# A change to a kernel

A Trainium2 kernel in raw Bass. Each change is traced through the code before it is run; then its result is given, and at the end why.

## The inputs

From the reference program:

~~~python
D_MODEL = 1024
BATCH = 1
SEQ = 256
DEPTH = 1
ATT_Q_HEADS = 8
ATT_KV_HEADS = 2
ATT_HEAD_DIM = 64
WINDOW = 128
ATT_BLOCK = 128
GLA_HEADS = 4
GLA_DK = 64
GLA_DV = 128
GLA_GATE_RANK = 16
GLA_GATE_NORMALIZER = 16.0
GLA_CHUNK = 64
N_EXPERTS = 32
TOP_K = 4
D_EXPERT = 1024
SWIGLU_LIMIT = 7.0
SWIGLU_ALPHA = 1.702
MOE_BLOCK = 128
NORM_EPS = 1e-6
ATT_WIDTH = ATT_Q_HEADS * ATT_HEAD_DIM
ATT_KV_WIDTH = ATT_KV_HEADS * ATT_HEAD_DIM
GLA_K_WIDTH = GLA_HEADS * GLA_DK
GLA_V_WIDTH = GLA_HEADS * GLA_DV
MIX_WIDTH = ATT_WIDTH + GLA_V_WIDTH
IN_SPLITS = (ATT_WIDTH, ATT_KV_WIDTH, ATT_KV_WIDTH, GLA_K_WIDTH, GLA_K_WIDTH, GLA_V_WIDTH, GLA_V_WIDTH, GLA_GATE_RANK)
IN_WIDTH = 2 * ATT_WIDTH + 2 * ATT_KV_WIDTH + 2 * GLA_K_WIDTH + 2 * GLA_V_WIDTH + GLA_GATE_RANK - ATT_WIDTH
D_FF = 2816
A_HEADS = 8
A_HEAD_DIM = 64
A_WIDTH = A_HEADS * A_HEAD_DIM
MOBA_BLOCK = 256
MOBA_TOPK = 3
Q_CHUNK = 64
G_GROUPS = 8
G_CHUNK = 128
G_WIDTH = 512
G_GROUP_DIM = G_WIDTH // G_GROUPS
def setup_inputs(seed=0):
    out = dict(first_inputs(seed))
    for name, value in second_inputs(seed + 1).items():
        if name != "x":
            out[name + "_2"] = value
    return out
def setup_inputs(seed=0):
    import zlib
    import numpy as np
    out = dict(_drawn_inputs(seed))
    spreads = {}
    factors = {'g_post_mix': 4.626,
     'g_post_ffn': 8.0,
     'g_gla_norm': 2.715,
     'sinks': 4.359,
     'b_router': 3.606,
     'b_mlp1': 7.807,
     'b_mlp2': 8.0,
     'ffn1_norm_2': 2.792,
     'mix_norm_2': 2.812,
     'gmlp_ln_g_2': 8.0,
     'gmlp_ln_b_2': 45.82,
     'gmlp_b_s_2': 3.798,
     'b_gate_2': 8.0,
     'ffn2_norm_2': 3.149}
    for name, (base, spread) in spreads.items():
        noise = np.random.default_rng([zlib.crc32(name.encode()), seed]).standard_normal(out[name].shape)
        drawn = base * np.exp(spread * noise) if base else spread * noise
        out[name] = __import__('jax').numpy.asarray(drawn.astype(out[name].dtype))
    for name, factor in factors.items():
        out[name] = (out[name] * factor).astype(out[name].dtype)
    return out
~~~

## The kernel

This version passes the check below. Parts that the changes do not touch are left out, as marked.

~~~python
from contextlib import ExitStack
import concourse.bass as bass
from concourse import mybir
F32 = mybir.dt.float32
F32R = mybir.dt.float32r
U32 = mybir.dt.uint32
I32 = mybir.dt.int32
ALU = mybir.AluOpType
ACT = mybir.ActivationFunctionType
AX = mybir.AxisListType
P = 128
S = 256
D = 1024
TT = S // P
KC = D // P
HALF = 512
EPS = 1e-6
NEG = -1e30
QH, KVH, HD = 8, 2, 64
GH, DK, DV, RANK = 4, 64, 128, 16
CH = 64
NCH = S // CH
E, TOPK = 32, 4
CAP = 64
MAXB = S // CAP
MAXOVER = S * TOPK // CAP
LIMIT, ALPHA = 7.0, 1.702
GATE_NORM = 16.0
FF = 2816
FB = FF // 256
GW, GG = 512, 8
SLOTS = 12
RAW, PAIRS = 4, 3
N_ADA = 6 * 4
N_MIX1 = N_ADA + 10 + 4
N_MOE = 12
C_MOE = N_MIX1
C_FFN1 = C_MOE + N_MOE * E
C_MIX2 = C_FFN1 + 3 * FB
C_FFN2 = C_MIX2 + 26
N_FFN = 3 * FB
def build(nc, a, out):
    ctx = ExitStack()
    with ctx:
        sb = lambda name, shape, dt=F32: ctx.enter_context(nc.sbuf_tensor(name, shape, dt))
        sem = lambda name: ctx.enter_context(nc.semaphore(name))
        PS = ctx.enter_context(nc.psum_tensor("PS", [P, 8, HALF], F32))
        X = sb("X", [P, TT, D])
        H = sb("H", [P, TT, D])
        HT = sb("HT", [P, KC, S])
        mod = sb("mod", [P, 6, D])
        gains = sb("gains", [P, 4, D])
        ss = sb("ss", [P, TT])
# ... lines 54 to 58 left out
        before = sb("before", [P, P])
# ... lines 60 to 67 left out
        with ExitStack() as first_block:
            ring = first_block.enter_context(nc.sbuf_tensor("ring", [P, SLOTS, 2048], F32))
            scr = first_block.enter_context(nc.sbuf_tensor("scr", [P, 9440], F32))
# ... lines 71 to 77 left out
        def cut(*shape, at, parts=P, of=None):
            n = 1
            for x in shape:
                n *= x
            v = (scr if of is None else of)[0:parts, at:at + n]
            if len(shape) == 1:
                return v
            names = "abcd"[:len(shape)]
            return v.rearrange(f"p ({' '.join(names)}) -> p {' '.join(names)}",
                               **{c: x for c, x in zip(names[1:], shape[1:])})
# ... lines 88 to 116 left out
        st = cut(3, 2, DV, at=7632)
# ... lines 118 to 121 left out
        PT = cut(2, HALF, at=6608)
# ... lines 123 to 147 left out
        G = cut(TT, E, at=392)
        Sel = cut(TT, E, at=456)
        oh = cut(TT, TOPK, E, at=520)
        rk = cut(TT, E, at=776)
        GT = cut(S, at=840)[0:E, :]
# ... lines 153 to 170 left out
        ys = gains[:, 0, 0:HALF]
# ... lines 172 to 175 left out
        weights_used = sem("weights_used")
        over_landed = [sem(f"over_landed{s}") for s in range(SLOTS)]
        over_used = sem("over_used")
# ... lines 179 to 189 left out
        x_ver = sem("x_ver")
        sq_ready = sem("sq_ready")
        var_ready = sem("var_ready")
        std_ready = sem("std_ready")
# ... lines 194 to 207 left out
        r_pe, r_dve, r_act = sem("r_pe"), sem("r_dve"), sem("r_act")
# ... lines 209 to 225 left out
                self.xs = sem(tag + "xs")
# ... lines 227 to 233 left out
                self.ys = sem(tag + "ys")
# ... lines 235 to 246 left out
        def landing(n):
            if n < C_FFN1:
                return landed[n % SLOTS], 16 * (n // SLOTS + 1)
            return landed2[(n - C_FFN1) % RAW], 16 * ((n - C_FFN1) // RAW + 1)
        two_rows = lambda w, j, c0=0: (slot_k2, w[:, 2 * j:2 * j + 2, c0:c0 + D])
        columns = lambda w, c0, n=256: (slot_k8, w[:, :, c0:c0 + n])
        def chunks_mix1():
            ada = lambda m: [two_rows(w_ada, j, m * D) for j in range(4)]
            win = [columns(w_in, 256 * c) for c in range(5)] + [columns(w_in, 2304, RANK)] + \
                [columns(w_in, 256 * c) for c in range(5, 9)]
            return ada(0) + ada(1) + win + ada(2) + ada(3) + ada(4) + ada(5) + \
                [two_rows(w_out, j) for j in range(4)]
        C_IN1, C_OUT1 = 8, N_MIX1 - 4
        ADA_CHUNK = (0, 4, 18, 22, 26, 30)
        ADA_BANKS = ((1, 2), (3, 5), (3, 2), (3, 2), (3, 2), (3, 0))
        def chunks_mix2():
            w_in2, w_g, w_o = kp(a["w_in_2"][0]), kp(a["w_gate_2"][0]), kp(a["w_out_2"][0])
            wa, wg = kp(a["w_branch_attn_2"][0]), kp(a["w_branch_gmlp_2"][0])
            gates = [(slot_k4, w_g[:, 4 * j:4 * j + 4, s * HALF:(s + 1) * HALF]) for s in range(4) for j in range(2)]
            return [columns(w_in2, 256 * c) for c in range(10)] + gates + \
                [two_rows(w, j) for w in (wa, wg) for j in range(2)] + [two_rows(w_o, j) for j in range(4)]
        C_GATE2, C_BR2, C_OUT2 = C_MIX2 + 10, C_MIX2 + 18, C_MIX2 + 22
        FFN_LOOPS, FFN_UNROLL = (FB - 1) // 4, 4
        FFN_TAIL = range(1 + FFN_LOOPS * FFN_UNROLL, FB)
# ... lines 271 to 274 left out
        def _(sp):
            def load(n, chunk):
                view, src = chunk
                if n >= C_FFN1:
                    sp.wait_ge(lo_ready, n - C_FFN1 + 1)
                elif n >= SLOTS:
                    sp.wait_ge(weights_used, n - SLOTS + 1)
                sp.dma_start(view(n)[:, :, 0:src.shape[2]], src).then_inc(landing(n)[0], 16)
            for n, c in enumerate(chunks_mix1()):
                load(n, c)
            def expert_chunk(e, j):
                if j < 8:
                    half, k = j // 4, j % 4
                    src = a["w_mlp1"][0, bass.ds(e, 1), 2 * k * P:(2 * k + 2) * P, half * D:(half + 1) * D]
                else:
                    k = j - 8
                    src = a["w_mlp2"][0, bass.ds(e, 1), 2 * k * P:(2 * k + 2) * P, :]
                return src.rearrange("e (k p) n -> p (e k) n", p=P)
            with sp.Fori(0, E) as e:
                for j in range(N_MOE):
                    n = C_MOE + j
                    sp.wait_ge(weights_used, e * N_MOE + (n - SLOTS + 1))
                    sp.dma_start(slot_k2(n), expert_chunk(e, j)).then_inc(landed[n % SLOTS], 16)
            sp.wait_ge(r_dve, R_LIST)
            n_over = sp.value_load(listi[0:1, 32:33], min_val=0, max_val=MAXOVER)
            with sp.If(n_over > 0):
                sp.wait_ge(weights_used, C_FFN1)
                sp.sem_inc(over_used, SLOTS)
                with sp.Fori(0, n_over) as i:
                    e = sp.value_load(listi[0:1, bass.ds(i, 1)], min_val=0, max_val=E - 1)
                    for j in range(N_MOE):
                        n = C_MOE + j
                        sp.wait_ge(over_used, i * N_MOE + (j + 1))
                        sp.dma_start(slot_k2(n), expert_chunk(e, j)).then_inc(over_landed[n % SLOTS], 16)
                sp.wait_ge(acc_done, 1)
            def ffn(c0, wg, wu, wd):
                def put(n, dst, src, i):
                    need = n - C_FFN1 + 1
                    sp.wait_ge(lo_ready, need if i is None else i * (3 * FFN_UNROLL) + need)
                    sp.dma_start(dst(n), src).then_inc(landing(n)[0], 16)
                def gate_up(b, i=None):
                    at = b * 256 if i is None else i * (256 * FFN_UNROLL) + b * 256
                    put(gate_chunk(c0, b), slot_k8, kp(wg)[:, :, bass.ds(at, 256)], i)
                    put(up_chunk(c0, b), slot_k8, kp(wu)[:, :, bass.ds(at, 256)], i)
                def down(b, i=None):
                    at = b * 256 if i is None else i * (256 * FFN_UNROLL) + b * 256
                    put(down_chunk(c0, b), slot_k2, kp(wd[bass.ds(at, 256), :]), i)
                gate_up(0)
                with sp.Fori(0, FFN_LOOPS) as i:
                    for b in range(1, 1 + FFN_UNROLL):
                        gate_up(b, i)
                        down(b - 1, i)
                for b in FFN_TAIL:
                    gate_up(b)
                    down(b - 1)
                down(FB - 1)
            sp.wait_ge(weights_used, C_FFN1)
            sp.sem_inc(lo_ready, RAW)
            ffn(C_FFN1, a["ffn1_w_gate_2"][0], a["ffn1_w_up_2"][0], a["ffn1_w_down_2"][0])
# ... lines 334 to 336 left out
            for t in range(TT):
                sp.wait_ge(x_ver, 5 * TT + t + 1)
                sp.dma_start(out[0, t * P:(t + 1) * P, :], H[:, t, :]).then_inc(stored, 16)
            sp.wait_ge(stored, 16 * TT)
        @block.gpsimd
        def _(pool):
            steps = [0]
            def step(ins):
                ins.then_inc(consts, 1)
                steps[0] += 1
# ... lines 347 to 361 left out
            def select(t, pattern, op, fill, base, cm):
                step(pool.affine_select(out=t, in_=t, compare_op=op, fill=fill, base=base,
                                        pattern=pattern, channel_multiplier=cm))
# ... lines 365 to 391 left out
            pool.dma_start(wsr, a["gmlp_w_s_2"][0].rearrange("g i j -> i g j")).then_inc(load_mix2, 16)
            pool.dma_start(bgate, row(a["b_gate_2"][0])).then_inc(load_mix2, 16)
            pool.dma_start(lng, row(a["gmlp_ln_g_2"][0])).then_inc(load_mix2, 16)
            pool.dma_start(lnb, row(a["gmlp_ln_b_2"][0])).then_inc(load_mix2, 16)
            pool.dma_start(bsT, a["gmlp_b_s_2"][0].rearrange("g i -> i g"),
                           allow_slow_non_contiguous=True).then_inc(load_mix2, 16)
            pool.wait_ge(load_mix2, 5 * 16)
            pool.affine_select(out=wsr, in_=wsr, compare_op=ALU.is_ge, fill=0.0, base=0,
                               pattern=[[0, GG], [-1, P]], channel_multiplier=1).then_inc(m2_pool, 1)
            pool.wait_ge(x_ver, 3 * TT)
            for m, g in ((3, "ffn2_norm_2"), (0, "final_norm_2")):
                src = a[g][0] if m == 3 else a[g]
                pool.dma_start(gains[:, m, :], row(src)).then_inc(load_gains3, 16)
        UNITS = [(0, 0, (0, 1, 2, 3)), (0, 1, (0, 1, 2, 3)),
                 (1, 0, (0, 1)), (1, 0, (2, 3)), (1, 1, (0, 1)), (1, 1, (2, 3))]
        NU = len(UNITS)
        SCB, TPB, OB = 4, 6, 2
        ATTN = [(qT, kT2, lambda b: b // 2, va, lambda b, par: (b // 2) * HD),
                (q2T, k2T, lambda b: b, v2, lambda b, par: (2 * b + par) * HD)]
        SCORES, PROBT = (sc, sc2), (PT, PT2)
        MASKS = ((causal0, window1), (causal0, causal1))
        @block.tensor
        def _(pe):
            def arrived(n):
                pe.wait_ge(*landing(n))
            def ada_part(m, bank):
                for j in range(4):
                    n = ADA_CHUNK[m] + j
                    arrived(n)
                    for k in range(2):
                        for h in range(2):
                            g = 32 * (2 * k + h)
                            mm = pe.matmul(PS[g:g + 32, bank, :], cb[:, 2 * j + k, :],
                                           slot_k2(n)[:, k, h * HALF:(h + 1) * HALF], start=(j == 0), stop=(j == 3))
                    mm.then_inc(weights_used, 1)
            def ada_sum(m, banks):
                pe.wait_ge(ada_sb, m + 1)
                for h in range(2):
                    pe.matmul(PS[:, banks[h], :], pick[:, h, :], apart, start=True, stop=True).then_inc(ada_ps, 1)
            def turn(stage):
                for t in range(TT):
                    pe.wait_ge(h_ready, TT * stage + t + 1)
                    for hf in range(2):
                        for k in range(4):
# ... lines 436 to 438 left out
                if stage < 2:
                    pe.wait_ge(turn_act, TT * (stage + 1))
                    pe.wait_ge(turn_dve, TT * (stage + 1))
                else:
                    pe.wait_ge(ht_lo, 2 * TT * (stage - 1))
            def cols_out(n, c0, M, bank, off):
                for k in range(KC):
                    mm = pe.matmul(PS[0:M, bank, off:off + S], slot_k8(n)[:, k, c0:c0 + M], HT[:, k, :],
                                   start=(k == 0), stop=(k == KC - 1))
                return mm
            def rows_out(n, c0, N, t, bank, off):
                for k in range(KC):
                    mm = pe.matmul(PS[:, bank, off:off + N], HT[:, k, t * P:(t + 1) * P],
                                   slot_k8(n)[:, k, c0:c0 + N], start=(k == 0), stop=(k == KC - 1))
                return mm
            def two_cols(n, bank):
                arrived(n)
                cols_out(n, 0, P, bank, 0)
                cols_out(n, P, P, bank, S).then_inc(weights_used, 1)
            def two_tiles(n, bank):
                arrived(n)
                rows_out(n, 0, S, 0, bank, 0)
                rows_out(n, 0, S, 1, bank, S).then_inc(weights_used, 1)
            def wide(n0, n_chunks, src, b0):
                for j in range(n_chunks):
                    arrived(n0 + j)
                    for k in range(2):
                        for t in range(TT):
                            for h in range(2):
                                mm = pe.matmul(PS[:, b0 + 2 * t + h, :], src[:, 2 * j + k, t * P:(t + 1) * P],
                                               slot_k2(n0 + j)[:, k, h * HALF:(h + 1) * HALF],
                                               start=(j == 0 and k == 0), stop=(j == n_chunks - 1 and k == 1))
                    mm.then_inc(weights_used, 1)
            def attention(z, fill):
                q, kk, kb, v, vc = ATTN[z]
                def scores(u):
                    n, par, blks = UNITS[u]
                    W = P * (n + 1)
                    if u >= 2:
                        pe.wait_ge(s_sc[z], u - 1)
                    for i, b in enumerate(blks):
                        mm = pe.matmul(PS[:, SCB + u % 2, i * W:(i + 1) * W],
                                       q[par * HD:(par + 1) * HD, b, n * P:(n + 1) * P],
                                       kk[par * HD:(par + 1) * HD, kb(b), 0:W], start=True, stop=True)
                    mm.then_inc(s_ps[z], 1)
                def turn_probs(u):
                    pe.wait_ge(s_p[z], u + 1)
                    if u >= 2:
                        pe.wait_ge(s_tev[z], u - 1)
                    for i in range(4):
                        mm = pe.transpose(PS[:, TPB + u % 2, i * P:(i + 1) * P],
                                          SCORES[z][:, u % 2, i * P:(i + 1) * P], ident[:])
                    mm.then_inc(s_tps[z], 1)
                def values(u):
                    n, par, blks = UNITS[u]
                    pe.wait_ge(s_tev[z], u + 1)
                    for i, b in enumerate(blks):
                        for kt in range(n + 1):
                            at = (i * (n + 1) + kt) * P
                            mm = pe.matmul(PS[par * HD:(par + 1) * HD, OB + b // 2, (b % 2) * S + n * P:(b % 2) * S + (n + 1) * P],
                                           v[:, kt, vc(b, par):vc(b, par) + HD], PROBT[z][:, u % 2, at:at + P],
                                           start=(kt == 0), stop=(kt == n))
                    mm.then_inc(s_o[z], 1)
# ... lines 502 to 611 left out
                for k in range(KC):
                    mm = pe.matmul(PS[:, 4, t * E:(t + 1) * E], HT[:, k, t * P:(t + 1) * P], wr[:, k, :],
                                   start=(k == 0), stop=(k == KC - 1))
            mm.then_inc(r_pe, 1)
            pe.wait_ge(r_dve, R_SEL)
            pe.matmul(PS[:, 5, 0:E], before[:], Sel[:, 0, :], start=True, stop=True)
            for at, second in ((E, before), (2 * E, ones)):
                pe.matmul(PS[:, 5, at:at + E], ones[:], Sel[:, 0, :], start=True, stop=False)
                pe.matmul(PS[:, 5, at:at + E], second[:], Sel[:, 1, :], start=False, stop=True)
            for t in range(TT):
                mm = pe.transpose(PS[0:E, 6, t * P:(t + 1) * P], G[:, t, :], ident[:])
            mm.then_inc(r_pe, 1)
            pe.wait_ge(r_dve, R_RANK)
            for t in range(TT):
                for h in range(2):
                    pe.matmul(PS[:, 2 * t + h, :], GT[:, t * P:(t + 1) * P], b2[:, h * HALF:(h + 1) * HALF],
                              start=True, stop=False, skip_group_check=True)
            def scatter(last=False):
                for t in range(TT):
                    for h in range(2):
                        mm = pe.matmul(PS[:, 2 * t + h, :], selgT[h * CAP:(h + 1) * CAP, t, :],
                                       ys[h * CAP:(h + 1) * CAP, :], start=False, stop=last, skip_group_check=True)
                return mm
            def expert_pass(s, i):
                def chunk(j):
                    n = C_MOE + j
                    pe.wait_ge(s.landed[n % SLOTS], i * 16 + 16 * (s.landed0[j] + 1))
                    return slot_k2(n)
                pe.wait_ge(s.sel, i + 1)
                for k in range(KC):
                    for t in range(TT):
                        mm = pe.matmul(PS[:, 7, k * CAP:(k + 1) * CAP], H[:, t, k * P:(k + 1) * P], sel[:, t, :],
                                       start=(t == 0), stop=(t == 1))
                mm.then_inc(s.gather, 1)
                pe.wait_ge(s.ys, i + 1)
                scatter()
                pe.wait_ge(s.xs, i + 1)
                for h in range(2):
                    for c in range(2):
                        bias = b1[:, h * D:(h + 1) * D].rearrange("e (f c) -> e c f", c=2)[:, c, :]
                        pe.matmul(PS[c * CAP:(c + 1) * CAP, 4 + h, :], eh, bias, start=True, stop=False)
                    for j in range(4):
                        w = chunk(4 * h + j).rearrange("p k (f c) -> p k c f", c=2)
                        for k in range(2):
                            for c in range(2):
                                mm = pe.matmul(PS[c * CAP:(c + 1) * CAP, 4 + h, :], xsT[:, 2 * j + k, :], w[:, k, c, :],
                                               start=False, stop=(j == 3 and k == 1))
                        mm.then_inc(s.used, 1)
                for t in range(TT):
                    mm = pe.transpose(PS[:, 7, t * P:(t + 1) * P], selg[:, t].rearrange("p a b -> p (a b)"), ident[:])
                mm.then_inc(s.selps, 1)
# ... lines 663 to 681 left out
            with pe.Fori(0, E) as i:
                expert_pass(main, i)
            pe.wait_ge(main.ys, E + 1)
            pe.wait_ge(r_dve, R_LIST)
            n_over = pe.value_load(listi[0:1, 32:33], min_val=0, max_val=MAXOVER)
            with pe.If(n_over > 0):
                with pe.Fori(0, n_over) as i:
                    expert_pass(over, i)
                pe.wait_ge(over.ys, n_over + 1)
            scatter(last=True).then_inc(acc_done, 1)
            def split(n, k, i=None):
                at = n - C_FFN1
                need = RAW + at + 1
                pe.wait_ge(lo_ready, need if i is None else i * (3 * FFN_UNROLL) + need)
                return [w[:, at % PAIRS, :].rearrange("p (k n) -> p k n", k=k) for w in (w_hi, w_lo)]
            def product(dst, stationary, moving, first=True, last=True):
                (k_n, s_hi, s_lo), (m_hi, m_lo) = stationary, moving
                for k in range(k_n):
                    for j, (x, y) in enumerate(((s_hi, m_hi), (s_hi, m_lo), (s_lo, m_hi))):
                        mm = pe.matmul(dst, x(k), y(k), start=(first and k == 0 and j == 0),
                                       stop=(last and k == k_n - 1 and j == 2))
                return mm
            def columns_split(n, bank, i=None):
                hi, lo = split(n, 8, i)
                for m in range(2):
                    cols = slice(m * P, (m + 1) * P)
                    mm = product(PS[:, bank, m * S:(m + 1) * S],
                                 (KC, lambda k: hi[:, k, cols], lambda k: lo[:, k, cols]),
                                 (lambda k: HT_hi[:, k, :], lambda k: HT_lo[:, k, :]))
                mm.then_inc(weights_used, 1)
            def rows_split(n, bank):
                hi, lo = split(n, 8)
                for t in range(TT):
                    toks = slice(t * P, (t + 1) * P)
                    mm = product(PS[:, bank, t * S:(t + 1) * S],
                                 (KC, lambda k: HT_hi[:, k, toks], lambda k: HT_lo[:, k, toks]),
                                 (lambda k: hi[:, k, :], lambda k: lo[:, k, :]))
                mm.then_inc(weights_used, 1)
            def gate_split(c):
                j = c % 2
                hi, lo = split(C_GATE2 + c, 4)
                for t in range(TT):
                    toks = slice(t * P, (t + 1) * P)
                    mm = product(PS[:, t, :], (4, lambda k: HT_hi[:, 4 * j + k, toks], lambda k: HT_lo[:, 4 * j + k, toks]),
                                 (lambda k: hi[:, k, :], lambda k: lo[:, k, :]), first=(j == 0), last=(j == 1))
                mm.then_inc(weights_used, 1)
            def wide_split(n0, n_chunks, src, b0):
                for j in range(n_chunks):
                    hi, lo = split(n0 + j, 2)
                    for k in range(2):
                        for t in range(TT):
                            x_hi, x_lo = [x[:, 2 * j + k, t * P:(t + 1) * P] for x in src]
                            for x, w in ((x_hi, hi), (x_hi, lo), (x_lo, hi)):
                                for h in range(2):
                                    mm = pe.matmul(PS[:, b0 + 2 * t + h, :], x, w[:, k, h * HALF:(h + 1) * HALF],
                                                   start=(j == 0 and k == 0 and x is x_hi and w is hi),
                                                   stop=(j == n_chunks - 1 and k == 1 and x is x_lo))
                    mm.then_inc(weights_used, 1)
            def ffn(c0, f):
                def gate_up(b, i=None):
                    for u, n in enumerate((gate_chunk(c0, b), up_chunk(c0, b))):
                        columns_split(n, 4 + 2 * (b % 2) + u, i)
                def down(b, i=None, last=False):
                    n = down_chunk(c0, b)
                    need = FB * f + b + 1
                    pe.wait_ge(ffn_a, need if i is None else i * FFN_UNROLL + need)
                    hi, lo = split(n, 2, i)
                    for m in range(2):
                        for t in range(TT):
                            for x, w in ((fa_hi, hi), (fa_hi, lo), (fa_lo, hi)):
                                for h in range(2):
                                    mm = pe.matmul(PS[:, 2 * t + h, :], x[:, b % 2, m, t * P:(t + 1) * P],
                                                   w[:, m, h * HALF:(h + 1) * HALF], start=False,
                                                   stop=(last and m == 1 and x is fa_lo), skip_group_check=True)
                    mm.then_inc(weights_used, 1)
                gate_up(0)
                zero_bank()
                with pe.Fori(0, FFN_LOOPS) as i:
                    for b in range(1, 1 + FFN_UNROLL):
                        gate_up(b, i)
                        down(b - 1, i)
                for b in FFN_TAIL:
                    gate_up(b)
                    down(b - 1)
                down(FB - 1, last=True)
            def zero_bank():
                for b in range(4):
                    pe.matmul(PS[:, b, :], zeros[0:1, 0:P], zeros[0:1, :], start=True, stop=False, skip_group_check=True)
# ... lines 770 to 781 left out
            def gates(c):
                if c >= 2 and c % 2 == 0:
                    pe.wait_ge(g2_dve, c // 2)
                gate_split(c)
# ... lines 786 to 811 left out
            turn(5)
            ffn(C_FFN2, 1)
        @block.scalar
        def _(act):
            count = [0]
            def link(ins):
                count[0] += 1
                ins.then_inc(act_step, 1)
                act.wait_ge(act_step, count[0])
            def norm(stage, src):
                for t in range(TT):
                    act.activation(H[:, t, :], src(t), ACT.Square, accum_out=ss[:, t:t + 1]).then_inc(sq_ready, 1)
                act.wait_ge(var_ready, stage + 1)
                act.activation(ss[:], ss[:], ACT.Sqrt).then_inc(std_ready, 1)
            def turned(stage):
                for t in range(TT):
                    act.wait_ge(turn_ps, 4 * stage + 2 * t + 1)
                    act.activation(HT[:, 0:4, t * P:(t + 1) * P], bank4(4 + 2 * t), ACT.Copy).then_inc(turn_act, 1)
            def turned_split(stage):
                for t in range(TT):
                    for hf in range(2):
                        act.wait_ge(turn_ps, 4 * stage + 2 * t + hf + 1)
                        act.activation(HT_hi[:, 4 * hf:4 * hf + 4, t * P:(t + 1) * P], bank4(4 + 2 * t + hf),
                                       ACT.Copy).then_inc(ht_hi, 1)
            def bank4(b):
                return PS[:, b, :].rearrange("p (k n) -> p k n", k=4)
            def bank2(b):
                return PS[:, b, :].rearrange("p (k n) -> p k n", k=2)
            def attention(z, dst, fill):
                def exps(u):
                    n, par, blks = UNITS[u]
                    W = P * (n + 1)
                    act.wait_ge(s_sc[z], u + 1)
                    if z == 0:
                        act.activation(am[:, u % 2, 3, 0:len(blks)], am[:, u % 2, 3, 0:len(blks)], ACT.Exp)
                    for i in range(len(blks)):
                        p = SCORES[z][:, u % 2, i * W:(i + 1) * W]
                        ins = act.activation(p, p, ACT.Exp, bias=am[:, u % 2, 1, i:i + 1], accum_out=am[:, u % 2, 2, i:i + 1])
                    ins.then_inc(s_exp[z], 1)
                def evac(u):
                    act.wait_ge(s_tps[z], u + 1)
                    if u >= 2:
                        act.wait_ge(s_o[z], u - 1)
                    act.activation(PROBT[z][:, u % 2, :], PS[:, TPB + u % 2, :], ACT.Copy).then_inc(s_tev[z], 1)
# ... lines 856 to 866 left out
            def ada(m, bank):
                act.wait_ge(weights_used, ADA_CHUNK[m] + 4)
                if m:
                    act.wait_ge(ada_ps, 2 * m)
                act.activation(apart, PS[:, bank, :], ACT.Copy).then_inc(ada_sb, 1)
# ... lines 872 to 885 left out
            def project(u):
                if u < 3:
                    return
                act.wait_ge(weights_used, C_IN1 + 4 + u)
                c = (u - 3) % 2
                if u in (3, 4):
                    act.activation(gv[:, :, c * S:(c + 1) * S], bank2(u % 2), ACT.Copy).then_inc(ev1_act, 1)
                elif u in (5, 6):
                    act.activation(gg[:, :, c * S:(c + 1) * S], bank2(u % 2), ACT.Silu).then_inc(ev1_act, 1)
# ... lines 895 to 923 left out
            ada(5, 3)
            act.wait_ge(gla_dve, G_VAR)
            act.activation(gst, gst, ACT.Sqrt).then_inc(gla_act, 1)
            act.wait_ge(gla_pe, 6)
            for b in range(2):
                act.activation(mixT[:, 4 + 2 * b:6 + 2 * b, :], bank2(6 + b), ACT.Copy).then_inc(gla_act, 1)
            psum_row = lambda t: PS[:, 2 * t:2 * t + 2, :].rearrange("p a b -> p (a b)")
            act.wait_ge(weights_used, N_MIX1)
            norm(1, psum_row)
            act.wait_ge(x_ver, TT)
            norm(2, lambda t: X[:, t, :])
            turned(1)
            act.wait_ge(r_dve, 1)
            for t in range(TT):
                ins = act.activation(gat[:, t, 0:TOPK], top8[:, t, 0:TOPK], ACT.Exp, bias=ssum[:, t:t + 1],
                                     accum_out=ssum[:, 2 + t:3 + t])
            ins.then_inc(r_act, 1)
            def expert_pass(s, i):
                def sigmoid(h):
                    act.wait_ge(s.xg[h], i + 1)
                    act.activation(sg, xg, ACT.Sigmoid, scale=ALPHA).then_inc(s.sg[h], 1)
                def hidden(h):
                    act.wait_ge(s.aps[h], i + 1)
                    off = 256 * (1 - h)
                    act.activation(aT[:, h].rearrange("p a b -> p (a b)"), PS[:, 7, off:off + 256], ACT.Copy).then_inc(s.at[h], 1)
                act.wait_ge(s.gather, i + 1)
                act.activation(xsT.rearrange("p a b -> p (a b)"), PS[:, 7, :], ACT.Copy).then_inc(s.xs, 1)
                sigmoid(0)
                act.wait_ge(s.selps, i + 1)
# ... lines 953 to 955 left out
                hidden(1)
                act.wait_ge(s.used, i * N_MOE + (s.used0 + N_MOE))
                act.activation(ys, PS[:, 6, :], ACT.Copy).then_inc(s.ys, 1)
            with act.Fori(0, E) as i:
                expert_pass(main, i)
            act.wait_ge(r_dve, R_LIST)
            n_over = act.value_load(listi[0:1, 32:33], min_val=0, max_val=MAXOVER)
            with act.If(n_over > 0):
# ... lines 964 to 968 left out
            def high(n, i=None):
                at = n - C_FFN1
                act.wait_ge(landed2[at % RAW], 16 * (at // RAW + 1) + (0 if i is None else i * (16 * 3 * FFN_UNROLL // RAW)))
                if at >= PAIRS:
                    used = n - PAIRS + 1
                    act.wait_ge(weights_used, used if i is None else i * (3 * FFN_UNROLL) + used)
                act.activation(w_hi[:, at % PAIRS, :], raw(n), ACT.Copy).then_inc(hi_ready, 1)
            def ffn(c0, f):
                def silu(b, i=None):
                    plus = lambda n, k: n if i is None else i * k + n
                    act.wait_ge(weights_used, plus(up_chunk(c0, b) + 1, 3 * FFN_UNROLL))
                    if FB * f + b:
                        act.wait_ge(ffn_a, plus(FB * f + b, FFN_UNROLL))
                    act.activation(fs, PS[:, 4 + 2 * (b % 2), :], ACT.Silu).then_inc(ffn_sg, 1)
                def block_of(b, i=None):
                    for n in range(3):
                        high(c0 + 3 * b + n, i)
                    silu(b, i)
                if f == 0:
                    high(c0 + 1)
                high(c0 + 2)
                silu(0)
                with act.Fori(0, FFN_LOOPS) as i:
                    for b in range(1, 1 + FFN_UNROLL):
                        block_of(b, i)
                for b in FFN_TAIL:
                    block_of(b)
            act.wait_ge(x_ver, 2 * TT)
            norm(4, lambda t: X[:, t, :])
            high(C_FFN1)
            turned_split(2)
            ffn(C_FFN1, 0)
            high(C_MIX2)
            high(C_MIX2 + 1)
            act.wait_ge(x_ver, 3 * TT)
            norm(5, lambda t: X[:, t, :])
            turned_split(3)
            for c in range(2, 10):
                high(C_MIX2 + c)
            for c in range(4):
                act.wait_ge(weights_used, C_MIX2 + 7 + c)
                dst = (zu, zv)[c // 2]
                act.activation(dst[:, :, (c % 2) * S:(c % 2 + 1) * S], bank2((6 + c) % 8),
                               ACT.Gelu_apprx_tanh).then_inc(ev2_act, 1)
                if c < 2:
# ... lines 1014 to 1016 left out
            act.wait_ge(m2_dve, 1)
            act.activation(lnv[:, :, 7], lnv[:, :, 7], ACT.Sqrt).then_inc(m2_act, 1)
            act.wait_ge(m2_pe, 1)
            for b in range(2):
# ... lines 1021 to 1028 left out
            for b in range(2):
                act.activation(gm_hi[:, 2 * b:2 * b + 2, :], bank2(4 + b), ACT.Copy).then_inc(m2_act, 1)
            high(C_OUT2)
            high(C_OUT2 + 1)
            turned_split(4)
            high(C_OUT2 + 2)
            high(C_OUT2 + 3)
            high(C_FFN2)
            high(C_FFN2 + 1)
            act.wait_ge(x_ver, 4 * TT)
            norm(6, lambda t: X[:, t, :])
            turned_split(5)
            ffn(C_FFN2, 1)
            act.wait_ge(x_ver, 5 * TT)
            norm(7, lambda t: X[:, t, :])
        @block.vector
        def _(dve):
            count = [0]
            def link(ins):
                count[0] += 1
                ins.then_inc(dve_step, 1)
                dve.wait_ge(dve_step, count[0])
            def bank4(b):
                return PS[:, b, :].rearrange("p (k n) -> p k n", k=4)
            def bank2(b):
                return PS[:, b, :].rearrange("p (k n) -> p k n", k=2)
            psum_row = lambda t: PS[:, 2 * t:2 * t + 2, :].rearrange("p a b -> p (a b)")
            def deviations(stage):
                dve.wait_ge(sq_ready, TT * (stage + 1))
                dve.tensor_scalar(ss[:], ss[:], 1.0 / D, EPS, ALU.mult, ALU.add).then_inc(var_ready, 1)
                dve.wait_ge(std_ready, stage + 1)
                link(dve.reciprocal(ss[:], ss[:]))
            def norm(stage, gain, shift=None, done=h_ready):
                deviations(stage)
                for t in range(TT):
                    ins = dve.scalar_tensor_tensor(out=H[:, t, :], in0=X[:, t, :], scalar=ss[:, t:t + 1], in1=gain,
                                                   op0=ALU.mult, op1=ALU.mult)
                    if shift is not None:
                        link(ins)
                        ins = dve.tensor_tensor(H[:, t, :], H[:, t, :], shift, ALU.add)
                    ins.then_inc(done, 1)
            def norm_add(stage, gain):
                deviations(stage)
                for t in range(TT):
                    link(dve.scalar_tensor_tensor(out=H[:, t, :], in0=psum_row(t), scalar=ss[:, t:t + 1], in1=gain,
                                                  op0=ALU.mult, op1=ALU.mult))
                    dve.tensor_tensor(X[:, t, :], X[:, t, :], H[:, t, :], ALU.add).then_inc(x_ver, 1)
            def add(scale):
                for t in range(TT):
                    dve.scalar_tensor_tensor(out=X[:, t, :], in0=psum_row(t), scalar=scale, in1=X[:, t, :],
                                             op0=ALU.mult, op1=ALU.add).then_inc(x_ver, 1)
            def turned(stage):
                for t in range(TT):
                    dve.wait_ge(turn_ps, 4 * stage + 2 * t + 2)
                    dve.tensor_copy(HT[:, 4:8, t * P:(t + 1) * P], bank4(5 + 2 * t)).then_inc(turn_dve, 1)
            def turned_split(stage):
                for t in range(TT):
                    for hf in range(2):
                        part = lambda T: T[:, 4 * hf:4 * hf + 4, t * P:(t + 1) * P]
                        dve.wait_ge(ht_hi, 2 * TT * (stage - 2) + 2 * t + hf + 1)
                        dve.tensor_tensor(part(HT_lo), bank4(4 + 2 * t + hf), part(HT_hi).bitcast(F32),
                                          ALU.subtract).then_inc(ht_lo, 1)
            def ada(m):
                for h in range(2):
                    dve.wait_ge(ada_ps, 2 * m + h + 1)
                    half = mod[:, m, h * HALF:(h + 1) * HALF]
                    dve.tensor_tensor(half, PS[:, ADA_BANKS[m][h], :], half, ALU.add).then_inc(ada_ev, 1)
# ... lines 1096 to 1113 left out
                def probs(u):
                    n, par, blks = UNITS[u]
                    W, nh = P * (n + 1), len(blks)
                    _, _, sm, sink, inv = [am[:, u % 2, x, 0:nh] for x in range(5)]
                    s3 = SCORES[z][:, u % 2, :].rearrange("p (i w) -> p i w", w=W)
                    dve.wait_ge(s_exp[z], u + 1)
                    if z == 0:
                        link(dve.tensor_tensor(sm, sm, sink, ALU.add))
                    link(dve.reciprocal(inv, sm))
                    dve.tensor_tensor(s3, s3, inv.unsqueeze(2).to_broadcast([P, nh, W]), ALU.mult).then_inc(s_p[z], 1)
# ... lines 1124 to 1155 left out
            def project(u):
                if u < 3:
                    dve.wait_ge(weights_used, C_IN1 + 4 + u)
                if u < 2:
                    dve.tensor_copy((gqT, gkT)[u], bank2(u)).then_inc(ev1_dve, 1)
                elif u == 2:
                    dve.tensor_copy(gaT, PS[0:RANK, 0, 0:S]).then_inc(ev1_dve, 1)
# ... lines 1163 to 1203 left out
            dve.wait_ge(gla_act, 6)
            dve.tensor_scalar(gst, gst, 1.0 / DV, EPS, ALU.mult, ALU.add).then_inc(gla_dve, 1)
            dve.wait_ge(gla_act, 7)
            link(dve.reciprocal(gst, gst))
# ... lines 1208 to 1232 left out
            link(ins)
            dve.tensor_scalar(ssum[:, 0:2], top8[:, :, 0], -1.0, None, ALU.mult).then_inc(r_dve, 1)
            for t in range(TT):
                ins = dve.max_index(idxu[:, t, :], top8[:, t, :], lg[:, t, :])
            link(ins)
            link(dve.tensor_copy(idxf, idxu[:]))
            dve.memset(G, 0.0)
            for t in range(TT):
                for k in range(TOPK):
                    ins = dve.tensor_scalar(oh[:, t, k, :], iota[:, 0:E], idxf[:, t, k:k + 1], None, ALU.is_equal)
            link(ins)
            dve.tensor_reduce(Sel, oh.rearrange("p t k e -> p t e k"), AX.X, ALU.add)
            dve.wait_ge(r_act, 1)
            link(dve.reciprocal(ssum[:, 4:6], ssum[:, 2:4]))
            for t in range(TT):
                ins = dve.tensor_scalar(gat[:, t, 0:TOPK], gat[:, t, 0:TOPK], ssum[:, 4 + t:5 + t], None, ALU.mult)
            link(ins)
            for k in range(TOPK):
                for t in range(TT):
                    ins = dve.scalar_tensor_tensor(out=G[:, t, :], in0=oh[:, t, k, :], scalar=gat[:, t, k:k + 1],
                                                   in1=G[:, t, :], op0=ALU.mult, op1=ALU.add)
                if k < TOPK - 1:
                    link(ins)
            ins.then_inc(r_dve, 1)
            dve.wait_ge(r_pe, 2)
            link(dve.scalar_tensor_tensor(out=rk, in0=PS[:, 5, 0:TT * E].rearrange("p (t e) -> p t e", t=TT),
# ... lines 1259 to 1262 left out
            dve.memset(selgT.rearrange("p a b -> p (a b)"), 0.0)
            dve.memset(ys, 0.0).then_inc(r_dve, 1)
            dve.wait_ge(r_dve, R_RANK)
            dve.sem_inc(main.ys, 1)
            row = lambda v: v[0:1]
# ... lines 1268 to 1280 left out
            link(dve.tensor_copy(listf[:, 32:33], row(cum)[:, E - 1:E]))
            dve.tensor_copy(listi[:, 0:33], listf[:, 0:33]).then_inc(r_dve, 1)
            def expert_pass(s, i, e, first):
                places = iota[:, first]
# ... lines 1285 to 1289 left out
                for h in range(2):
                    u = PS[:, 4 + h, :]
                    dve.wait_ge(s.used, i * N_MOE + (s.used0 + 4 * h + 4))
                    dve.tensor_scalar(xg, u[0:CAP], LIMIT, None, ALU.min).then_inc(s.xg[h], 1)
                    dve.tensor_scalar(xl, u[CAP:2 * CAP], LIMIT, -LIMIT, ALU.min, ALU.max).then_inc(s.dve, 1)
# ... lines 1295 to 1301 left out
                dve.wait_ge(s.selps, i + 1)
            dve.wait_ge(r_dve, R_LIST)
            with dve.Fori(0, E) as i:
                expert_pass(main, i, i, slice(0, CAP))
# ... lines 1306 to 1312 left out
            def low(n, i=None):
                at = n - C_FFN1
                dve.wait_ge(hi_ready, at + 1 if i is None else i * (3 * FFN_UNROLL) + (at + 1))
                dve.tensor_tensor(w_lo[:, at % PAIRS, :], raw(n), w_hi[:, at % PAIRS, :].bitcast(F32),
                                  ALU.subtract).then_inc(lo_ready, 1)
            def ffn(c0, f):
                def hidden(b, i=None):
                    plus = lambda n, k: n if i is None else i * k + n
                    hi, lo = [v[:, b % 2].rearrange("p a b -> p (a b)") for v in (fa_hi, fa_lo)]
                    dve.wait_ge(ffn_sg, plus(FB * f + b + 1, FFN_UNROLL))
                    dve.tensor_tensor(fa, fs, PS[:, 5 + 2 * (b % 2), :], ALU.mult).then_inc(ffn_step, 1)
                    dve.wait_ge(ffn_step, plus(2 * (FB * f + b) + 1, 2 * FFN_UNROLL))
                    dve.tensor_copy(hi, fa).then_inc(ffn_step, 1)
                    dve.wait_ge(ffn_step, plus(2 * (FB * f + b) + 2, 2 * FFN_UNROLL))
                    dve.tensor_tensor(lo, fa, hi.bitcast(F32), ALU.subtract).then_inc(ffn_a, 1)
                def block_of(b, i=None):
                    for n in range(3):
                        low(c0 + 3 * b + n, i)
                    hidden(b, i)
                if f == 0:
                    low(c0 + 1)
                low(c0 + 2)
                hidden(0)
                with dve.Fori(0, FFN_LOOPS) as i:
                    for b in range(1, 1 + FFN_UNROLL):
                        block_of(b, i)
                for b in FFN_TAIL:
                    block_of(b)
                if f == 0:
                    low(C_MIX2)
                    low(C_MIX2 + 1)
                dve.wait_ge(weights_used, c0 + N_FFN)
                add(0.5)
# ... lines 1346 to 1360 left out
            def gate(s):
                dve.wait_ge(weights_used, C_GATE2 + 2 * s + 2)
                b = bgate[:, s * HALF:(s + 1) * HALF].unsqueeze(1).to_broadcast([P, TT, HALF])
                dve.tensor_tensor(gt[s // 2][:, s % 2], PS[:, 0:2, :], b, ALU.add).then_inc(g2_dve, 1)
# ... lines 1365 to 1377 left out
            link(ins)
            dve.tensor_scalar(lnv[:, :, 7], lnv[:, :, 7], EPS, None, ALU.add).then_inc(m2_dve, 1)
            dve.wait_ge(m2_act, 1)
            link(dve.reciprocal(lnv[:, :, 7], lnv[:, :, 7]))
# ... lines 1382 to 1424 left out
            dve.wait_ge(load_gains3, 2 * 16)
            norm(6, gains[:, 3, :])
            turned_split(5)
            ffn(C_FFN2, 1)
            norm(7, gains[:, 0, :], done=x_ver)
    return nc
N_CONST = 23
G_QK, G_K2, G_AT, G_ST, G_VAR, G_OG = 2, 4, 5, 6, 7, 8
A_K2T, A_MIXT = 5, 9
R_SEL, R_RANK, R_LIST = 2, 3, 4
M2_LN, M2_GM = 2, 3
M2_WST, M2_GMT = 3, 5
_INS = ["x", "c", "w_ada", "b_ada", "g_pre_mix", "g_post_mix", "g_pre_ffn", "g_post_ffn", "w_in", "w_gla_gate_up",
        "b_gla_gate", "g_gla_norm", "sinks", "w_out", "w_router", "b_router", "w_mlp1", "b_mlp1", "w_mlp2", "b_mlp2",
        "ffn1_norm_2", "ffn1_w_gate_2", "ffn1_w_up_2", "ffn1_w_down_2", "mix_norm_2", "w_in_2", "gmlp_ln_g_2",
        "gmlp_ln_b_2", "gmlp_w_s_2", "gmlp_b_s_2", "w_branch_attn_2", "w_branch_gmlp_2", "w_gate_2", "b_gate_2",
        "w_out_2", "ffn2_norm_2", "ffn2_w_gate_2", "ffn2_w_up_2", "ffn2_w_down_2", "final_norm_2"]
def kernel(**inputs):
    import numpy as np
# ... lines 1444 to 1447 left out
    for name in _INS:
        v = np.ascontiguousarray(inputs[name])
        arrays[f"in_{name}"] = v
        aps[name] = nc.dram_tensor(f"in_{name}", v.shape, mybir.dt.from_np(v.dtype), kind="ExternalInput").ap()
    out = nc.dram_tensor("out_0", (1, S, D), F32, kind="ExternalOutput").ap()
# ... lines 1453 to 1456 left out
~~~

## The check

Each version is built for the chip and then run in the instruction-level simulator with its race detector on. The run must end, and the outputs must be finite and agree with the reference within bounds. A version can fail by a data race, a semaphore race, a deadlock, NaN or inf, wrong values, a read of memory that it has not written, or a refusal by the build. The simulator fills memory that was never written with NaN and refuses most reads of bytes that still belong to an earlier tile.

## Change 1, to the kernel above

~~~diff
--- before.py
+++ after.py
@@ -298,12 +298,12 @@
             sp.wait_ge(r_dve, R_LIST)
             n_over = sp.value_load(listi[0:1, 32:33], min_val=0, max_val=MAXOVER)
             with sp.If(n_over > 0):
-                sp.wait_ge(weights_used, C_FFN1)
                 sp.sem_inc(over_used, SLOTS)
                 with sp.Fori(0, n_over) as i:
                     e = sp.value_load(listi[0:1, bass.ds(i, 1)], min_val=0, max_val=E - 1)
                     for j in range(N_MOE):
                         n = C_MOE + j
+                        sp.wait_ge(weights_used, C_FFN1 - N_MOE + j + 1)
                         sp.wait_ge(over_used, i * N_MOE + (j + 1))
                         sp.dma_start(slot_k2(n), expert_chunk(e, j)).then_inc(over_landed[n % SLOTS], 16)
                 sp.wait_ge(acc_done, 1)
@@ -618,6 +618,7 @@
             for at, second in ((E, before), (2 * E, ones)):
                 pe.matmul(PS[:, 5, at:at + E], ones[:], Sel[:, 0, :], start=True, stop=False)
                 pe.matmul(PS[:, 5, at:at + E], second[:], Sel[:, 1, :], start=False, stop=True)
+            pe.wait_ge(r_dve, R_G)
             for t in range(TT):
                 mm = pe.transpose(PS[0:E, 6, t * P:(t + 1) * P], G[:, t, :], ident[:])
             mm.then_inc(r_pe, 1)
@@ -643,13 +644,15 @@
                         mm = pe.matmul(PS[:, 7, k * CAP:(k + 1) * CAP], H[:, t, k * P:(k + 1) * P], sel[:, t, :],
                                        start=(t == 0), stop=(t == 1))
                 mm.then_inc(s.gather, 1)
-                pe.wait_ge(s.ys, i + 1)
-                scatter()
-                pe.wait_ge(s.xs, i + 1)
                 for h in range(2):
                     for c in range(2):
                         bias = b1[:, h * D:(h + 1) * D].rearrange("e (f c) -> e c f", c=2)[:, c, :]
                         pe.matmul(PS[c * CAP:(c + 1) * CAP, 4 + h, :], eh, bias, start=True, stop=False)
+                    if h == 0:
+                        pe.wait_ge(s.xs, i + 1)
+                    else:
+                        pe.wait_ge(s.ys, i + 1)
+                        scatter()
                     for j in range(4):
                         w = chunk(4 * h + j).rearrange("p k (f c) -> p k c f", c=2)
                         for k in range(2):
@@ -818,11 +821,13 @@
                 count[0] += 1
                 ins.then_inc(act_step, 1)
                 act.wait_ge(act_step, count[0])
-            def norm(stage, src):
-                for t in range(TT):
+            def norm(stage, src, version=None):
+                for t in range(TT):
+                    if version is not None:
+                        act.wait_ge(x_ver, TT * version + t + 1)
                     act.activation(H[:, t, :], src(t), ACT.Square, accum_out=ss[:, t:t + 1]).then_inc(sq_ready, 1)
-                act.wait_ge(var_ready, stage + 1)
-                act.activation(ss[:], ss[:], ACT.Sqrt).then_inc(std_ready, 1)
+                    act.wait_ge(var_ready, TT * stage + t + 1)
+                    act.activation(ss[:, t:t + 1], ss[:, t:t + 1], ACT.Sqrt).then_inc(std_ready, 1)
             def turned(stage):
                 for t in range(TT):
                     act.wait_ge(turn_ps, 4 * stage + 2 * t + 1)
@@ -930,8 +935,7 @@
             psum_row = lambda t: PS[:, 2 * t:2 * t + 2, :].rearrange("p a b -> p (a b)")
             act.wait_ge(weights_used, N_MIX1)
             norm(1, psum_row)
-            act.wait_ge(x_ver, TT)
-            norm(2, lambda t: X[:, t, :])
+            norm(2, lambda t: X[:, t, :], 0)
             turned(1)
             act.wait_ge(r_dve, 1)
             for t in range(TT):
@@ -993,15 +997,13 @@
                         block_of(b, i)
                 for b in FFN_TAIL:
                     block_of(b)
-            act.wait_ge(x_ver, 2 * TT)
-            norm(4, lambda t: X[:, t, :])
+            norm(4, lambda t: X[:, t, :], 1)
             high(C_FFN1)
             turned_split(2)
             ffn(C_FFN1, 0)
             high(C_MIX2)
             high(C_MIX2 + 1)
-            act.wait_ge(x_ver, 3 * TT)
-            norm(5, lambda t: X[:, t, :])
+            norm(5, lambda t: X[:, t, :], 2)
             turned_split(3)
             for c in range(2, 10):
                 high(C_MIX2 + c)
@@ -1035,12 +1037,10 @@
             high(C_OUT2 + 3)
             high(C_FFN2)
             high(C_FFN2 + 1)
-            act.wait_ge(x_ver, 4 * TT)
-            norm(6, lambda t: X[:, t, :])
+            norm(6, lambda t: X[:, t, :], 3)
             turned_split(5)
             ffn(C_FFN2, 1)
-            act.wait_ge(x_ver, 5 * TT)
-            norm(7, lambda t: X[:, t, :])
+            norm(7, lambda t: X[:, t, :], 4)
         @block.vector
         def _(dve):
             count = [0]
@@ -1053,14 +1053,15 @@
             def bank2(b):
                 return PS[:, b, :].rearrange("p (k n) -> p k n", k=2)
             psum_row = lambda t: PS[:, 2 * t:2 * t + 2, :].rearrange("p a b -> p (a b)")
-            def deviations(stage):
-                dve.wait_ge(sq_ready, TT * (stage + 1))
-                dve.tensor_scalar(ss[:], ss[:], 1.0 / D, EPS, ALU.mult, ALU.add).then_inc(var_ready, 1)
-                dve.wait_ge(std_ready, stage + 1)
-                link(dve.reciprocal(ss[:], ss[:]))
+            def deviation(stage, t):
+                st = ss[:, t:t + 1]
+                dve.wait_ge(sq_ready, TT * stage + t + 1)
+                dve.tensor_scalar(st, st, 1.0 / D, EPS, ALU.mult, ALU.add).then_inc(var_ready, 1)
+                dve.wait_ge(std_ready, TT * stage + t + 1)
+                link(dve.reciprocal(st, st))
             def norm(stage, gain, shift=None, done=h_ready):
-                deviations(stage)
-                for t in range(TT):
+                for t in range(TT):
+                    deviation(stage, t)
                     ins = dve.scalar_tensor_tensor(out=H[:, t, :], in0=X[:, t, :], scalar=ss[:, t:t + 1], in1=gain,
                                                    op0=ALU.mult, op1=ALU.mult)
                     if shift is not None:
@@ -1068,8 +1069,8 @@
                         ins = dve.tensor_tensor(H[:, t, :], H[:, t, :], shift, ALU.add)
                     ins.then_inc(done, 1)
             def norm_add(stage, gain):
-                deviations(stage)
-                for t in range(TT):
+                for t in range(TT):
+                    deviation(stage, t)
                     link(dve.scalar_tensor_tensor(out=H[:, t, :], in0=psum_row(t), scalar=ss[:, t:t + 1], in1=gain,
                                                   op0=ALU.mult, op1=ALU.mult))
                     dve.tensor_tensor(X[:, t, :], X[:, t, :], H[:, t, :], ALU.add).then_inc(x_ver, 1)
@@ -1241,7 +1242,7 @@
                 for k in range(TOPK):
                     ins = dve.tensor_scalar(oh[:, t, k, :], iota[:, 0:E], idxf[:, t, k:k + 1], None, ALU.is_equal)
             link(ins)
-            dve.tensor_reduce(Sel, oh.rearrange("p t k e -> p t e k"), AX.X, ALU.add)
+            dve.tensor_reduce(Sel, oh.rearrange("p t k e -> p t e k"), AX.X, ALU.add).then_inc(r_dve, 1)
             dve.wait_ge(r_act, 1)
             link(dve.reciprocal(ssum[:, 4:6], ssum[:, 2:4]))
             for t in range(TT):
@@ -1431,7 +1432,7 @@
 N_CONST = 23
 G_QK, G_K2, G_AT, G_ST, G_VAR, G_OG = 2, 4, 5, 6, 7, 8
 A_K2T, A_MIXT = 5, 9
-R_SEL, R_RANK, R_LIST = 2, 3, 4
+R_SEL, R_G, R_RANK, R_LIST = 2, 3, 4, 5
 M2_LN, M2_GM = 2, 3
 M2_WST, M2_GMT = 3, 5
 _INS = ["x", "c", "w_ada", "b_ada", "g_pre_mix", "g_post_mix", "g_pre_ffn", "g_post_ffn", "w_in", "w_gla_gate_up",
~~~

### Trace

1. The hunks in order.
   - SP overflow loop: the single `sp.wait_ge(weights_used, C_FFN1)` becomes a wait per chunk, `C_FFN1 - N_MOE + j + 1`. It touches the ring slots, `over_landed`, `over_used`.
   - PE router: `pe.wait_ge(r_dve, R_G)` before the transposes of `G` into bank 6.
   - PE `expert_pass`: bias matmuls of bank 4 move above the `s.xs` wait; the `s.ys` wait and `scatter()` (banks 0-3) move into h = 1.
   - ACT `norm`: each token tile now does Square, wait, Sqrt on its own `ss` column, with an optional `x_ver` wait; five callers pass `version` 0, 1, 2, 3, 4.
   - DVE `deviations` becomes `deviation(stage, t)`; `norm` and `norm_add` call it per tile.
   - DVE router: `Sel` reduce gains an increment of `r_dve`; the constants become 2, 3, 4, 5.

2. SP overflow loads. Does chunk j overwrite a slot that PE still reads? C_MOE = 38, N_MOE = SLOTS = 12, C_FFN1 = 422. Chunk j of the last expert and chunk j of an overflow pass have the same slot, (38 + j) % 12. For j = 0 the wait is 411; the last expert begins after 410 uses, so 411 means its chunk 0 is consumed. For j = 11 the wait is 422. The main loop, continued to e = 32, would give 32*12 + (38 + j - 12 + 1) = 411 + j, the same number. That main rule, `e * N_MOE + (n - SLOTS + 1)`, therefore agrees for every j. Old data had landed in that slot before PE consumed it, so the two DMA writes are ordered too.

3. On later overflow trips the new wait is already met and `over_used` governs: i = 1, j = 0 needs 13, which is the 12 from `sp.sem_inc` plus PE's first use. SP's 12 now come earlier, before the main passes end. Can an over-pass wait be met wrongly by that? PE's increments follow landings on `over_landed`, which SP issues after its `sem_inc`, so the sum has one order. The FFN start still waits for `weights_used` at C_FFN1 and, on the overflow branch, `acc_done`. Closed.

4. `r_dve` counts. Increments on DVE in order: the `ssum` negate gives 1, `Sel` gives 2, the last `G` gives 3, `dve.memset(ys, 0.0)` gives 4, `listi` gives 5. Constants are R_SEL 2, R_G 3, R_RANK 4, R_LIST 5. ACT's `act.wait_ge(r_dve, 1)` is before all of them. Every named wait keeps its event.

5. PE's early rank matmuls. They read `Sel`, whose own completion carries the 2, and `before` and `ones`. Bank 5 was last used by the turned copy that DVE made; `turn` waits for `turn_act` and `turn_dve` first. Between `Sel` and `G`, DVE adds only `dve.wait_ge(r_act, 1)` to what PE learns, and nothing in the rank matmuls depends on that exponent. DVE reads bank 5 only after `r_pe` 2, which follows the transposes. Those read `G` after R_G = 3. The final `G` operation carries the increment and the VectorE queue is strict FIFO by the Trainium skill's page on the Tensor engine, with the pipeline drained between operations by its page on the Vector engine.

6. Bias matmul moved up: are `eh` and `b1` ready? The waits that used to precede it are `s.sel`, `s.ys`, `s.xs`. ACT's xs rests on `act.wait_ge(s.gather, i + 1)`, which itself rests on `s.sel`; ys for trip i comes from ACT in trip i - 1. Neither can carry news of an `eh` written by DVE in trip i beyond what `s.sel` carries. The lines that write `eh` are left out, but the order they need can only have come through `s.sel`, which still precedes. For trip 0, DVE's `dve.sem_inc(main.ys, 1)` comes before its expert loop, hence before `s.sel`. Nothing was lost.

7. Bank 4 overwritten by the next trip's bias: has DVE read it? In trip i - 1 DVE reads `u[0:CAP]` and `u[CAP:2 * CAP]` of bank 4, then bank 5. Its selection for trip i is later in its queue, and PE waits `s.sel` at i + 1 before the bias. ACT never reads banks 4 and 5 in the printed pass. In trip i, DVE reads bank 4 after `used0 + 4` while PE writes bank 5 and banks 0-3. No shared bank in flight. At trip 0, bank 5's rank read precedes `s.sel` on DVE as well.

8. Accumulation bits: the bias has `start=True` on partitions 0-63 and 64-127 separately, different quadrants, so one does not clear the other. `scatter` lies between bank 5's bias and its products, but writes banks 0-3 only, without start. The zero region stays within one bank, as the Trainium skill's PSUM page says. Sums are unchanged.

9. `scatter` moved: inputs are `selgT` and `ys` of the previous trip. ACT overwrites `ys` only after `s.used` reaches used0 + 12 of this trip; PE issues `scatter` before the fifth use. The transposes that feed `selgT`, and the `s.selps` increment, still follow both h halves. The copy into `selgT` is left out; the printed order around it is kept, and DVE's pass ends at its `s.selps` wait.

10. Other dependents of the moved waits: does PE write bank 6 or bank 7 too early? Products into bank 6 come after the h loop, hence after the `s.ys` wait. Transposes into bank 7 follow the `s.xs` wait, after ACT's read of bank 7 for `xsT`. First `xsT` use at h = 0, j = 0 also follows it. Deadlock: ACT posts xs(i) after ys(i - 1) in its own queue, so waiting xs and then ys cannot form a cycle.

11. Norm counts. Per stage each of `sq_ready`, `var_ready`, `std_ready` rises by TT = 2. Stage 0: 1, 2. Stage 2, t = 0: 5 on all three. Stage 7, t = 1: 16. Handshake at stage 1: ACT Square t0 gives sq 3; DVE gives var 3; ACT Sqrt gives std 3; DVE applies t0 while ACT squares t1 (sq 4); DVE gives var 4 after t0. Neither engine waits for a later item of the other. Stage 0 and 3 ACT calls are in left-out lines; the old scheme needed every stage in sequence as well.

12. Versions against old waits: norm 2 had TT = 2, new waits 1 and 2; norm 4 had 4, new 3 and 4; norm 5: 5 and 6; norm 6: 7 and 8; norm 7: 9 and 10. All `x_ver` increments printed come from DVE in order, so a count names one tile.

13. Is the early Square a race? At norm 2, t0, ACT writes `H[:, 0]` and `ss[:, 0:1]` once `x_ver` is 1. That increment sits on the `X` add, DVE's last reader of `H[:, 0]`, and its reader of `ss[:, 0:1]` is linked ahead of it. Meanwhile DVE handles tile 1, other columns. PSUM: in stage 1, ACT squares banks 2-3 while DVE reads banks 0-1; different banks, no collision. For norms 5 and 7, `add(0.5)` on tile 1 touches `X[:, 1]` and banks 2-3 while ACT reads `X[:, 0]` from SBUF.

14. The output: SP waits 11 and then 12, and sends `H[:, 0]` while ACT squares into `H[:, 1]`. Tile 1 leaves only after DVE's final write. The one-column `tensor_scalar`, Sqrt and reciprocal on `[P, 1]` are SBUF operands and legal. The local `st` in `deviation` hides the outer `st` only inside that function.

15. Weighing. No fault was found in the printed lines. The riskiest new access is the bias write into bank 4 ahead of the xs and ys waits; `pe.wait_ge(s.sel, i + 1)`, following DVE's reads in its queue, closes it. The remaining doubt is in left-out parts of `expert_pass` and any other caller of the norm. The forecast is a pass.

Verdict before the run: it passes the check (chance of passing: 87 in 100).

### Result

The version passed the check.

## Why change 1 passed

A near version failed with a semaphore race:

~~~text
SemaphoreRace: PE (I-1478) increments semaphore 125:over_used from 12 to 13 and is not ordered after SP (I-6341)'s wait for it >= 2, which can be met by Pool (I-706) (incremented it to 2) and also by this update: on hardware the wait may pass after either.
~~~

From that version to this one:

~~~diff
--- before.py
+++ after.py
@@ -299,8 +299,10 @@
             n_over = sp.value_load(listi[0:1, 32:33], min_val=0, max_val=MAXOVER)
             with sp.If(n_over > 0):
+                sp.sem_inc(over_used, SLOTS)
                 with sp.Fori(0, n_over) as i:
                     e = sp.value_load(listi[0:1, bass.ds(i, 1)], min_val=0, max_val=E - 1)
                     for j in range(N_MOE):
                         n = C_MOE + j
+                        sp.wait_ge(weights_used, C_FFN1 - N_MOE + j + 1)
                         sp.wait_ge(over_used, i * N_MOE + (j + 1))
                         sp.dma_start(slot_k2(n), expert_chunk(e, j)).then_inc(over_landed[n % SLOTS], 16)
@@ -397,7 +399,4 @@
             pool.affine_select(out=wsr, in_=wsr, compare_op=ALU.is_ge, fill=0.0, base=0,
                                pattern=[[0, GG], [-1, P]], channel_multiplier=1).then_inc(m2_pool, 1)
-            for j in range(N_MOE):
-                pool.wait_ge(weights_used, C_FFN1 - N_MOE + j + 1)
-                pool.sem_inc(over_used, 1)
             pool.wait_ge(x_ver, 3 * TT)
             for m, g in ((3, "ffn2_norm_2"), (0, "final_norm_2")):
~~~

The fragile point is who supplies the first twelve counts of `over_used`. On trip 0, SP waits for values 1 to 12 there. PE also increments that semaphore, and its first overflow use needs, of SP's overflow loads, only chunk 0's landing, so it is ordered after SP's wait for 1 but not after the wait for 2.

The near version supplied the counts one by one from Pool (`pool.sem_inc(over_used, 1)`). The wait for 2 could then be met by Pool's second increment or by PE's 12 to 13, which is the pair the message names.

Here `sp.sem_inc(over_used, SLOTS)` stands in SP's own stream before its loop. All twelve counts are there before any trip 0 wait, and no PE overflow increment can precede them, because PE needs a load that SP issues later. From trip 1 on, a wait for `i * N_MOE + (j + 1)` is 13 or more and counts PE's uses in order. The release of the slots is carried separately by `sp.wait_ge(weights_used, C_FFN1 - N_MOE + j + 1)`, 411 to 422, which matches the main rule continued to expert 32.

The deciding rule fits the message: an increment that a wait did not count, but that could also meet it, must be ordered after the wait or after the increments that the wait counted.

On a chip. No chip run of this version is shown, and a pass in the simulator leaves that open.

The trace in hindsight. The forecast was right. Steps 2 and 3 decided it: 411 + j agrees with the main loop's rule at expert 32, and SP's twelve counts precede PE's increments. Step 3 asked the very question on which the near version failed. Step 4's last sentence is inexact: the `R_SEL` wait moves from the last `G` operation to the `Sel` reduce, as step 5 itself uses. Step 5 leans on the Vector pipeline's drain, which the Trainium skill says is no fence for a same-engine read-after-write; the order it needs is the increment on the last `G` operation. Steps 6, 7, 9 and 10 rest partly on left-out lines of `expert_pass`, and step 11 on the unseen ACT calls of stages 0 and 3. The pass settles those doubts for the checker only.

To carry over. When one wait per pass is split into waits per slot, check who increments the credit semaphore: initial counts given by a `sem_inc` in the waiting engine's own stream before its first wait cannot be confused with the consumer's later increments, while counts trickled from a third engine can.
